# A change to a kernel

A Trainium2 kernel in raw Bass. Each change is traced through the code before it is run; then its result is given, and at the end why.

## The inputs

From the reference program:

~~~python
D_MODEL = 1024
BATCH = 1
SEQ = 1024
DEPTH = 2
DEC_BATCH = 8
DEC_SEQ = 8
PAST_LEN = 1024
PAGE_SIZE = 128
HEAD_DIM = 64
NSA_HEADS = 8
NSA_KV_HEADS = 2
NSA_GROUP = NSA_HEADS // NSA_KV_HEADS
NSA_WIDTH = NSA_HEADS * HEAD_DIM
KV_WIDTH = NSA_KV_HEADS * HEAD_DIM
NSA_COLS = NSA_WIDTH + 6 * KV_WIDTH + 3 * NSA_HEADS
RWKV_HEADS = 8
RWKV_WIDTH = RWKV_HEADS * HEAD_DIM
MIX_WIDTH = NSA_WIDTH + RWKV_WIDTH
DECAY_LORA = 64
ICLR_LORA = 64
GATE_LORA = 128
RW_COLS = 3 * RWKV_WIDTH + DECAY_LORA + ICLR_LORA + GATE_LORA
RW_SPLITS = (RWKV_WIDTH, RWKV_WIDTH + DECAY_LORA, 2 * RWKV_WIDTH + DECAY_LORA,
             3 * RWKV_WIDTH + DECAY_LORA, 3 * RWKV_WIDTH + DECAY_LORA + ICLR_LORA)
IN_COLS = NSA_COLS + RW_COLS
CMP_BLOCK = 32
CMP_STRIDE = 16
CMP_HIDDEN = 256
SEL_BLOCK = 64
SEL_TOPK = 8
N_LOCAL_BLOCKS = 2
WINDOW = 256
QUERY_BLOCK = 128
D_FF = 2752
CONV_WIDTH = 3
ROPE_THETA = 10000.0
NORM_EPS = 1e-6
GN_EPS = 64e-5
NEG_BIG = -1e30
~~~

The reference program's inputs, by name, type and shape:

~~~text
x_prompt: float32 [1, 1024, 1024]
x_sample: float32 [8, 8, 1024]
cache_kv: float32 [2, 80, 128, 4, 2, 64]
page_table: int32 [8, 8]
state_win: float32 [2, 8, 256, 2, 2, 64]
state_wkv: float32 [2, 8, 8, 64, 64]
state_shift: float32 [2, 8, 1792]
state_conv: float32 [2, 8, 2, 2752]
norm_mix: float32 [2, 1024]
w_in: float32 [2, 1024, 3096]
cmp_pe: float32 [2, 2, 32, 64]
cmp_w1: float32 [2, 2, 2048, 256]
cmp_w2: float32 [2, 2, 256, 64]
rw_mu: float32 [2, 1792]
rw_w0: float32 [2, 512]
rw_w_b: float32 [2, 64, 512]
rw_a0: float32 [2, 512]
rw_a_b: float32 [2, 64, 512]
rw_g_b: float32 [2, 128, 512]
rw_k_k: float32 [2, 512]
rw_k_a: float32 [2, 512]
rw_r_k: float32 [2, 8, 64]
rw_gn_w: float32 [2, 512]
rw_gn_b: float32 [2, 512]
w_out: float32 [2, 1024, 1024]
norm_ffn: float32 [2, 1024]
ffn_w_gate: float32 [2, 1024, 2752]
ffn_w_up: float32 [2, 1024, 2752]
ffn_conv_w: float32 [2, 3, 2752]
ffn_conv_b: float32 [2, 2752]
ffn_w_down: float32 [2, 2752, 1024]
norm_final: float32 [1024]
~~~

## The kernel

This version passes the check below. Parts that the changes do not touch are left out, as marked.

~~~python
from contextlib import ExitStack, contextmanager
import itertools
import math
import numpy as np
import concourse.bass as bass
from concourse import mybir
F32 = mybir.dt.float32
F32R = mybir.dt.float32r
I32 = mybir.dt.int32
ALU = mybir.AluOpType
ACT = mybir.ActivationFunctionType
AX = mybir.AxisListType
P = 128
# ... lines 14 to 23 left out
HD = 64
# ... lines 25 to 33 left out
SCALE = HD ** -0.5
NEG = -1e30
GROUPS = [(0, 384), (384, 384), (768, 320)]
BANK = 512
E05 = math.exp(-0.5)
_W = [("ident", P), ("ones", P), ("blk", P), ("gmask", P), ("gmask_s", P), ("lev", 6 * CH),
# ... lines 40 to 47 left out
def constants():
    c = np.zeros((P, CW), np.float32)
    def put(name, a):
        o, w = CO[name]
        a = np.asarray(a, np.float32).reshape(a.shape[0], -1)
        c[:a.shape[0], o:o + w] = a
    p = np.arange(P)
    put("ident", np.eye(P))
    put("ones", np.ones((P, P)))
    put("blk", p[:, None] // 64 == p[None, :] // 64)
# ... lines 58 to 120 left out
    for n, after in zip(nums, nums[1:] + [None]):
# ... lines 122 to 132 left out
_NUMBER = itertools.count()
class Scope(ExitStack):
# ... lines 135 to 137 left out
    def sb(self, name, shape, dt=F32, side=None):
        return self.enter_context(self.nc.sbuf_tensor(f"{name}_{next(_NUMBER)}", shape, dt, side=side))
    def place(self, base, tiles):
        out = []
        for name, shape in tiles:
            out.append(self.nc.alloc_sbuf_tensor_at(f"{name}_{next(_NUMBER)}", shape, F32, offset=base))
            base += math.prod(shape[1:]) * 4
        return out
    def shared(self, tiles):
        size = max(math.prod(shape[1:]) * 4 for _, shape, _ in tiles)
        self.sb("shared", [P, size // 4], F32, "right")
        return [self.nc.alloc_sbuf_tensor_at(f"{name}_{next(_NUMBER)}", shape, dt, offset=self.nc.sbuf_top) for name, shape, dt in tiles]
def ds(start, size):
    return bass.ds(start, size)
def bc(ap, n):
    return ap.unsqueeze(len(ap.shape)).to_broadcast([*ap.shape, n])
def mid(ap, n):
    return ap.unsqueeze(1).to_broadcast([ap.shape[0], n, ap.shape[1]])
def f32(ap):
    return ap.bitcast(F32)
CHUNK = 2
# ... lines 159 to 161 left out
UNITS = [(hp, g) for g in range(3) for hp in range(4)]
FEATURE_STEPS = 4 * len(UNITS)
AHEAD = 4
def alternate(nsa, features):
    done = 0
    for i in range(1, NSA_STEPS + 1):
        next(nsa)
        while done < FEATURE_STEPS and done * (NSA_STEPS - AHEAD) < FEATURE_STEPS * i:
            next(features)
            done += 1
    assert next(nsa, "end") == "end" and next(features, "end") == "end"
def projections(nc, ps, cst, cbuf, ptab, carried, l, first, first_in, qT, ksT, kwT, vs, vw, gate, wend, kcz, vcz, A, O, X):
    nf = len(F_ORDER)
    names = ("x_in0 x_in1 x_in2 x_in3 x_in4 g_in const_in in_misc w_in0 w_in1 w_in2 w_hi w_ready x_hi x_split squared acc_done summed sums_read rooted rs_ready rs9_ready rs9_scaled products "
             "raw_copied scaled edges mixed0 mixed raw_read sent0 sent1 shift_kept tanned "
             "n_done n_copied n_turned n_kept ta_done rotated gates_made kv_kept0 kv_kept1 kv_kept2 "
             "rk_in0 rk_in1 z_done gates_ready picked sq_ready sq_done spread cum_ready prev_ready decays ak_ready guarded kr_rooted recip_ready k_ready "
             "kkn_ready kka_ready out_ready pool_out f_kept rk_kept vec1 seed")
    with Scope(nc) as sc, stage(nc, names) as (
            block, x_in0, x_in1, x_in2, x_in3, x_in4, g_in, const_in, in_misc, w_in0, w_in1, w_in2, w_hi, w_ready, x_hi, x_split, squared, acc_done, summed, sums_read, rooted, rs_ready, rs9_ready, rs9_scaled, products,
            raw_copied, scaled, edges, mixed0, mixed, raw_read, sent0, sent1, shift_kept, tanned,
            n_done, n_copied, n_turned, n_kept, ta_done, rotated, gates_made, kv_kept0, kv_kept1, kv_kept2,
            rk_in0, rk_in1, z_done, gates_ready, picked, sq_ready, sq_done, spread, cum_ready, prev_ready, decays, ak_ready, guarded, kr_rooted, recip_ready, k_ready,
# ... lines 185 to 190 stand in the diff
        wl = sc.sb("pr_wl", [P, 2, KD * 280], F32R)
        work = sc.sb("pr_work", [P, 4 * NT])
        raw = work[:, 0:2 * NT].rearrange("p (u t) -> p u t", u=2)
        xm = work[:, 2 * NT:4 * NT].rearrange("p (u t) -> p u t", u=2)
        sq = raw
        rsm = sc.sb("pr_rsm", [P, 2, NB, NQ + 1])
        rs9 = sc.sb("pr_rs9", [P, TT])
# ... lines 198 to 203 left out
        vec = sc.sb("pr_vec", [P, 4, 4])
        vk = sc.sb("pr_vk", [P, 4])
        restart = sc.sb("pr_restart", [P, 448])
        cs = sc.sb("pr_cs", [P, TT, 64])
        kvt = sc.sb("pr_kvt", [P, 3, 256])
        tb = sc.sb("pr_tb", [P, 4, P])
# ... lines 210 to 226 stand in the diff
            i, k, kt = pieces[j]
            if i < nf:
                return w_raw[:, j % 3, :].rearrange("p (k m) -> p k m", k=KD)
            w = NSA_GROUPS[i - nf][1]
            return w_raw[:, j % 3, 0:2 * w].rearrange("p (k m) -> p k m", k=2)
        def weights(tile, i):
# ... lines 233 to 245 left out
        def load_unit(sp, n):
            hp, grp = UNITS[n]
            o, w = GROUPS[grp]
            for i, f in enumerate((hp, hp + 4)):
                sp.dma_start(f_in[:, n % 2, i, 0:w], X["xmT"][f, :, o:o + w]).then_inc(rk_in[n % 2], 16)
        def store_unit(sp, n):
            hp, grp = UNITS[n]
# ... lines 253 to 255 left out
            sp.dma_start(X["rk"][hp, :, o:o + w], f_rk[:, 0:w]).then_inc(rk_kept, 16)
            sp.wait_ge(out_ready, n + 1)
            sp.dma_start(X["arbk"][c:c + w // CH, :, hp].rearrange("c p n -> p c n"), f_out[:, 0:w // CH].rearrange("p c a t -> p c (a t)")).then_inc(f_kept, 16)
# ... lines 259 to 262 left out
        def nsa_sync(sp):
            for s in range(NSA_STEPS):
# ... lines 265 to 268 left out
                if 0 <= d < len(NSA_GROUPS) * TT:
                    n, t = divmod(d, TT)
                    m = tokens(t)
                    rows = slice(t * P, t * P + m)
                    if n < 3:
                        sp.wait_ge(rotated, 2 * d + 2)
                        dst = O["kvrows"][l, rows, 256 * n:256 * n + 256] if n < 2 else X["winr"][rows, :]
# ... lines 276 to 282 left out
        def features_sync(sp):
            for n, (hp, grp) in enumerate(UNITS):
# ... lines 285 to 299 left out
        def _(sp):
# ... lines 301 to 356 left out
        def _(pool):
            def split_piece(j):
# ... lines 359 to 368 left out
                for c in range(kt // CHUNK):
                    k, kr = slice(k0 + c * CHUNK, k0 + (c + 1) * CHUNK), slice(c * CHUNK, (c + 1) * CHUNK)
                    pool.tensor_copy(hi[:, k, :], src[:, kr, :]).then_inc(w_hi, 1)
                    pool.wait_ge(w_hi, chunk0[j] + c + 1)
                    pool.tensor_tensor(lo[:, k, :], src[:, kr, :], f32(hi[:, k, :]), ALU.subtract).then_inc(w_ready, 1)
# ... lines 374 to 379 left out
            def features_pool():
                for n, (hp, grp) in enumerate(UNITS):
# ... lines 382 to 398 left out
        def nsa_tensor(pe):
            def turn(d):
# ... lines 401 to 408 left out
                for i in range(1 if n < 3 else 2):
                    mm = pe.transpose(ps[:, b + i * P:b + i * P + m], kvt[0:m, d % 3, i * P:(i + 1) * P], cst["ident"][0:m, 0:m])
# ... lines 411 to 427 left out
        def features_tensor(pe):
            for n, (hp, grp) in enumerate(UNITS):
# ... lines 430 to 434 left out
                    pe.wait_ge(gates_ready, 2 * n)
                for half in range(2):
                    m = pe.matmul(ps[:, (5 + half) * BANK:(5 + half) * BANK + w], lora[64 * half:64 * half + 64, hp * P:(hp + 1) * P],
                                  wa[64 * half:64 * half + 64, o:o + w], start=True, stop=True)
                m.then_inc(z_done, 1)
                yield
                yield
# ... lines 442 to 452 stand in the diff
        def _(pe):
            def rows_of(i, k):
                high, low = weights(wh, i), weights(wl, i)
                bank = 3 * (i % 2)
                for j, (w, x) in enumerate(((high, xh), (high, xl), (low, xh))):
                    for b, (o, cols) in enumerate(GROUPS):
                        m = pe.matmul(ps[:, (bank + b) * BANK:(bank + b) * BANK + cols], w[:, k, :], x[:, k, o:o + cols],
# ... lines 460 to 473 left out
            for b, (o, w) in zip(sum_banks, GROUPS):
                pe.matmul(ps[:, b * BANK:b * BANK + w], cst["ones"], rs[:, o:o + w], start=True, stop=True)
            for t in range(TT):
                w = tokens(t)
                m = pe.matmul(ps[0:w, 6 * BANK + 400 + t:6 * BANK + 401 + t], rs[:, t * P:t * P + w], cst["ones"][:, 0:1], start=True, stop=True)
            m.then_inc(summed, 1)
            for i in range(2 if l == 0 else 0, nf):
# ... lines 481 to 484 left out
                if i - 3 in K_TILES:
                    q = K_TILES.index(i - 3)
                    pe.wait_ge(picked, 2)
                    pe.wait_ge(sq_ready, q + 1)
                    for g, at in enumerate(SPANS):
                        m = pe.matmul(ps[32 * g:32 * g + 32, 7 * BANK:7 * BANK + 384], pick[:, 6 - 2 * q:38 - 2 * q], sqk[:, at:at + 384], start=(q == 0), stop=(q == 3))
# ... lines 491 to 536 left out
        def features_scalar(act):
            for n, (hp, grp) in enumerate(UNITS):
# ... lines 539 to 551 left out
                act.activation(f_sw[:, 0:w], ps[:, 5 * BANK:5 * BANK + w], ACT.Sigmoid, bias=vec[:, 0, hp:hp + 1]).then_inc(gates_ready, 1)
                act.activation(a, ps[:, 6 * BANK:6 * BANK + w], ACT.Sigmoid, bias=vec[:, 1, hp:hp + 1]).then_inc(gates_ready, 1)
# ... lines 554 to 566 left out
        def _(act):
# ... lines 568 to 582 left out
            for i in range(nf):
# ... lines 584 to 601 left out
                if i == nf - 3:
                    act.wait_ge(guarded, 1)
                    act.activation(kr[0:96, :], kr[0:96, :], ACT.Sqrt).then_inc(kr_rooted, 1)
# ... lines 605 to 608 left out
        def nsa_vector(dve):
            for s in range(NSA_STEPS):
                if s < len(NSA_GROUPS) * TT:
# ... lines 612 to 614 left out
                    x = kvt[0:m, s % 3, 0:heads * HD].rearrange("p (h e d) -> p h e d", h=heads, e=2)
# ... lines 616 to 625 left out
                    dve.tensor_tensor(x1, ta, tc, ALU.subtract).then_inc(rotated, 1)
                    dve.tensor_tensor(x2, td, te, ALU.add).then_inc(rotated, 1)
                yield
        def features_vector(dve):
            def removals(n):
                hp, grp = UNITS[n]
# ... lines 632 to 635 left out
                if grp < 2:
                    dve.tensor_copy(wend[:, hp, 6 * grp:6 * grp + 6], f_w[:, CH - 1:w:CH])
                else:
                    dve.tensor_copy(wend[:, hp, 12:NCH], f_w[:, CH - 1:256:CH])
                    dve.tensor_copy(wend[:, hp, NCH:NCH + NB], f_w[:, 256 + NQ - 1:w:NQ])
                dve.wait_ge(kka_ready, n + 1)
                for e in range(2):
                    hf = slice(64 * e, 64 * e + 64)
                    m = dve.tensor_tensor(f_out[hf, 0:c, 2 + e, :], parts(f_kk[n % 2])[hf], parts(f_wi)[hf], ALU.mult)
                m.then_inc(out_ready, 1)
            for n, (hp, grp) in enumerate(UNITS):
# ... lines 647 to 659 left out
                dve.tensor_tensor(f_sw[:, 0:w], f_cum[:, 0:w], f_sw[:, 0:w], ALU.subtract).then_inc(prev_ready, 1)
# ... lines 661 to 664 left out
                dve.tensor_scalar(f_k2[:, 0:w], a, vec[:, 3, hp:hp + 1], vk[:, hp:hp + 1], ALU.mult, ALU.add).then_inc(ak_ready, 1)
# ... lines 666 to 670 left out
                dve.wait_ge(spread, n + 1)
                dve.scalar_tensor_tensor(out=kk, in0=k_in, scalar=vec[:, 2, hp:hp + 1], in1=ps[:, 7 * BANK:7 * BANK + w], op0=ALU.mult, op1=ALU.mult).then_inc(kkn_ready, 1)
# ... lines 673 to 675 left out
                for e in range(2):
                    hf = slice(64 * e, 64 * e + 64)
# ... lines 678 to 685 left out
        def _(dve):
            dve.memset(rs9[:, :], 1.0).then_inc(rs9_scaled, 1)
            dve.memset(pick[:, :], 0.0).then_inc(picked, 1)
            if l == 0:
                dve.wait_ge(g_in, 16)
                for k in range(KD):
                    dve.wait_ge(x_hi, k + 1)
                    dve.scalar_tensor_tensor(out=xl[:, k, :], in0=xr[k % 5], scalar=g[:, k:k + 1], in1=f32(xh[:, k, :]), op0=ALU.mult, op1=ALU.subtract).then_inc(x_split, 1)
# ... lines 694 to 701 left out
            dve.wait_ge(rs9_scaled, 1)
            dve.tensor_scalar(rs9[:, 0:TT - 1], ps[:, 6 * BANK + 400:6 * BANK + 400 + TT - 1], 1.0 / D, 1e-6, ALU.mult, ALU.add)
            dve.tensor_scalar(rs9[0:NS, TT - 1:TT], ps[0:NS, 6 * BANK + 400 + TT - 1:6 * BANK + 400 + TT], 1.0 / D, 1e-6, ALU.mult, ALU.add)
            for b, (o, w) in zip(sum_banks, GROUPS):
                m = dve.tensor_scalar(rs[:, o:o + w], ps[:, b * BANK:b * BANK + w], 1.0 / D, 1e-6, ALU.mult, ALU.add)
            m.then_inc(sums_read, 1)
            dve.memset(raw[:, :, 0:1], 0.0)
# ... lines 709 to 715 stand in the diff
            dve.reciprocal(rs9[:, :], rs9[:, :]).then_inc(rs9_ready, 1)
            dve.reciprocal(rs[:, :], rs[:, :]).then_inc(rs_ready, 1)
            dve.wait_ge(rs_ready, 1)
            for i, f in enumerate(F_ORDER):
                u = i % 2
                to = wa[:, :] if i == 0 else xm[:, u, :]
                dve.wait_ge(raw_copied, i + 1)
# ... lines 723 to 734 left out
                dve.tensor_tensor(to[:, 0:SEQ], raw[:, u, 0:SEQ], raw[:, u, 1:SEQ + 1], ALU.subtract)
                dve.tensor_tensor(xs, rsm[:, u, :, 0:NQ], rq, ALU.subtract).then_inc(mixed0, 1)
# ... lines 737 to 739 left out
                dve.scalar_tensor_tensor(out=xs, in0=xs, scalar=mu[:, f:f + 1], in1=rq, op0=ALU.mult, op1=ALU.add).then_inc(mixed, 1)
                dve.wait_ge(mixed, i + 1)
                dve.sem_inc(raw_read, 1)
                if i == nf - 4:
                    dve.wait_ge(sq_done, 4)
                    dve.tensor_scalar(kr[0:96, :], ps[0:96, 7 * BANK:7 * BANK + U], 1e-24, None, ALU.max).then_inc(guarded, 1)
# ... lines 746 to 755 stand in the diff
SCAN_STEPS = 19 * PAIRS
SAMPLE_STEPS = 4 + 16 * NB + 9
LEAD = 10
ROWS_IN = 16 * (PAGES + 3)
def turns(scan, sample, chunk):
    done = 0
    for i in range(1, SCAN_STEPS + 1):
        if i <= LEAD:
            next(chunk)
        next(scan)
        while done * (SCAN_STEPS - LEAD) < SAMPLE_STEPS * (i - LEAD):
            next(sample)
            done += 1
    assert next(scan, "end") == "end" and next(sample, "end") == "end" and next(chunk, "end") == "end"
def scan_with_samples(nc, ps, cst, l, first, first_in, early, early_in, rows_early_in, scan_kept, wend, kcz, vcz, qT, gate, ptab, A, O, X):
    HALF = (slice(0, 64), slice(64, 128))
    OTHER = (slice(64, 128), slice(0, 64))
# ... lines 773 to 785 left out
    with Scope(nc) as sc, stage(nc, f"{scan_names} {sample_names} {chunk_names}") as (block, *sems):
# ... lines 787 to 801 left out
        base = nc.sbuf_base
        region = sc.sb("sc_region", [P, 13600])
        kvp2, kvc, kt, ksT, wT = sc.place(base, (("sa_kvp", [P, 2, 4, 1024]), ("sa_kvc", [P, 4, 4, P]), ("sa_kt", [P, 4, 8, 64]), ("sa_ksT", [P, 2, 512]), ("sa_wT", [P, 272])))
        (_, _, eG, eAT, eCT, eXX, eys, ep1, ebkr, eUV, eGV, eyo, eAM, eS8, emasks) = sc.place(base, (
            ("sc_arbk_at", [P, 4, 4, CH]), ("sc_vT_at", [P, 4, CH]), ("sc_G", [P, 2, 4, P]), ("sc_AT", [P, 4, CH]), ("sc_CT", [P, LEVELS, 4, CH]),
            ("sc_XX", [P, 2, 4, CH]), ("sc_ys", [P, 4, CH]), ("sc_p1", [P, 4, 64]), ("sc_bkr", [P, 4, P]), ("sc_UV", [P, 2, 4, 64]), ("sc_GV", [P, 2, 4, 64]),
            ("sc_yo", [P, 4, 64]), ("sc_AM", [P, 2, 4, NB, CH]), ("sc_S8", [P, 4, NB, 64]), ("sc_masks", [P, sum(w for _, w in parts)])))
# ... lines 809 to 814 left out
        egmask, seqt, seqp = (eoff[name] for name, _ in parts)
        w1 = sc.sb("cp_w1", [P, 2, 16, 256])
        w2 = sc.sb("cp_w2", [P, 2, 2, HD])
# ... lines 818 to 840 left out
        vc = sc.sb("sa_vc", [64, 2, HD])
# ... lines 842 to 855 left out
        o2 = sc.sb("sa_o", [64, 2, HD])
# ... lines 857 to 899 left out
        def chunk_tensor(pe):
# ... lines 901 to 907 left out
            for h in range(4):
                pe.transpose(ps[:, BC + h * P:BC + (h + 1) * P], earbk[:, h, 2:4, :].rearrange("p a t -> p (a t)"), cst["ident"])
            for h in range(4):
                for e in range(2):
                    o = BD + e * 256 + h * 64
                    m = pe.matmul(ps[OTHER[e], o:o + 64], evT[:, h, :], cst["ident"][:, 64 * e:64 * e + 64], start=True, stop=True)
# ... lines 914 to 1022 left out
        def chunk_vector(dve):
# ... lines 1024 to 1067 left out
            for h, b in enumerate((BA, BD, BC, BB)):
# ... lines 1069 to 1071 left out
                dve.tensor_tensor(eS8[:, h], eS8[:, h], bc(wend[:, h, NCH:NCH + NB], 64), ALU.mult).then_inc(e_s_ready, 1)
# ... lines 1073 to 1098 left out
        def scan_tensor(pe):
            pe.wait_ge(zeroed, 1)
            for p in range(PAIRS):
                u = p % 2
                for s in range(2):
# ... lines 1104 to 1124 left out
                    for h in range(4):
                        pe.transpose(ps[:, tb + h * P:tb + (h + 1) * P], arbk[:, u, s, h, 2:4, :].rearrange("p a t -> p (a t)"), cst["ident"])
                    for h in range(4):
                        for e in range(2):
                            o = vb + e * 256 + h * 64
                            m = pe.matmul(ps[OTHER[e], o:o + 64], vT[:, u, s, h, :], cst["ident"][:, 64 * e:64 * e + 64], start=True, stop=True)
# ... lines 1131 to 1338 left out
        def sample_tensor(pe):
# ... lines 1340 to 1342 left out
            for c in range(NB + 1):
                u = c % 2
                kvp, wk, kn, wn = kvp2[:, u], wk2[:, u], kn2[:, u], wn2[:, u]
                for i in range(2):
# ... lines 1347 to 1354 left out
                    for kg in (2 * i, 2 * i + 1):
                        for n in range(4):
                            o = (4 + kg) * BANK + n * P
                            m = pe.transpose(ps[:, o:o + P], kvc[:, n, kg, :], cst["ident"])
                    m.then_inc(k_turned, 1)
                    yield
                for kv in range(2):
                    for half in range(2):
                        b = (4 + 2 * kv + half) * BANK
                        for part in range(2):
# ... lines 1365 to 1372 left out
                            if c == 0 and kv == 0 and half == 0 and part == 0:
                                pe.wait_ge(weighed, 32)
                                for n in range(4):
                                    m = pe.matmul(ps[:, BD + n:BD + n + 1], wsum[:, n * P:(n + 1) * P], cst["ones"][:, 0:1], start=True, stop=True)
# ... lines 1377 to 1379 left out
                if c < NB:
                    pe.wait_ge(row_in[u], ROWS_IN * (c // 2 + 1))
                    for e in range(2):
                        pe.wait_ge(hid_ready, 4 * c + e + 1)
                        for n in range(4):
                            o = (4 + e) * BANK + n * P
                            m = pe.transpose(ps[:, o:o + P], kvp[:, n, e * 512 + 256:e * 512 + 384], cst["ident"])
                        m.then_inc(sel_turned, 1)
                    pe.wait_ge(hid_ready, 4 * c + 3)
                    for n in range(2):
                        pe.transpose(ps[:, BC + n * P:BC + (n + 1) * P], wk[:, n, 0:P], cst["ident"])
                    pe.transpose(ps[:, BC + 256:BC + 264], wn[:, 0:P], cst["ident"][0:8, 0:8])
                    pe.transpose(ps[:, BC + 264:BC + 272], kn[:, 0:P], cst["ident"][0:8, 0:8]).then_inc(win_turned, 1)
# ... lines 1393 to 1426 left out
                pe.transpose(ps[0:64, BC + 320:BC + 384], pg[:, 1:65], cst["ident"][0:64, 0:64])
                for n in range(2):
                    pe.transpose(ps[:, BC + n * 64:BC + n * 64 + 64], sw[:, n * P:(n + 1) * P], cst["ident"][0:64, 0:64])
                pe.transpose(ps[0:8, BC + 128:BC + 192], sw[:, 256:264], cst["ident"][0:64, 0:64]).then_inc(p_turned, 1)
# ... lines 1431 to 1437 left out
                for n in range(2):
                    for g in range(2):
                        pe.matmul(oo[g], pwT[:, n, 32 * g:32 * g + 32], wk[:, n, P + g * HD:P + (g + 1) * HD], start=(n == 0), stop=False)
                for g in range(2):
                    m = pe.matmul(oo[g], pwT[0:8, 2, 32 * g:32 * g + 32], wn[:, P + g * HD:P + (g + 1) * HD], start=False, stop=True)
# ... lines 1443 to 1447 left out
                for n in range(8):
                    pe.transpose(ps[:, BA + n * 64:BA + n * 64 + 64], s_[:, n * P:(n + 1) * P], cst["ident"][0:64, 0:64])
                pe.transpose(ps[0:8, BB:BB + 64], s_[:, 1024:1032], cst["ident"][0:64, 0:64]).then_inc(s_turned, 1)
# ... lines 1451 to 1453 left out
                for n in range(8):
                    e, pp = n // 4, n % 4
                    for g in range(2):
                        pe.matmul(oo[g], pT[:, n, 32 * g:32 * g + 32], kvp[:, pp, e * 512 + 384 + g * HD:e * 512 + 384 + (g + 1) * HD], start=(n == 0), stop=False)
                for g in range(2):
                    m = pe.matmul(oo[g], pT[0:8, 8, 32 * g:32 * g + 32], kn[:, P + g * HD:P + (g + 1) * HD], start=False, stop=True)
# ... lines 1460 to 1533 left out
        def sample_vector(dve):
            step = Chain(dve, chain_sem)
            dve.memset(pg[:, :], 0.0)
            dve.memset(kcz[:, :], 0.0)
            dve.memset(vcz[:, :], 0.0)
# ... lines 1539 to 1546 left out
            step(dve.tensor_reduce(gsel[:, :, :].rearrange("p b c -> p (b c)"), gv, AX.X, ALU.add))
            yield
            for c in range(NB + 1):
# ... lines 1550 to 1567 left out
                if c == NB:
                    for g in range(2):
                        hf = slice(64 * g, 64 * g + 64)
                        dve.tensor_copy(kcz[hf, hf], ps[hf, BD:BD + 64])
                        dve.tensor_copy(vcz[hf, hf], ps[hf, BD + 64:BD + 128]).then_inc(kc_kept, 1)
# ... lines 1573 to 1578 left out
                step(dve.tensor_reduce(st[:, 0:1], ps[0:64, BD + 256:BD + 319], AX.X, ALU.max))
# ... lines 1580 to 1592 left out
                step(dve.tensor_reduce(im[:, :], pg[:, 1:69].rearrange("p (s c) -> p s c", c=4), AX.X, ALU.add))
# ... lines 1594 to 1606 left out
                for e in range(2):
                    dve.tensor_tensor_reduce(out=s_[:, e * 512:(e + 1) * 512].rearrange("p (s t) -> p s t", s=16),
                                             in0=ps[0:64, (4 + e) * BANK:(5 + e) * BANK].rearrange("p (s t) -> p s t", s=16),
                                             in1=bc(sel[:, 0, 0:16], 32), scale=-SCALE, scalar=3e38, op0=ALU.add, op1=ALU.min, accum_out=st[:, 8 + e:9 + e])
                step(dve.tensor_tensor_reduce(out=s_[:, 1024:1032], in0=s_[:, 1024:1032], in1=sel[:, 0, 16:17].to_broadcast([64, 8]), scale=-SCALE,
                                              scalar=3e38, op0=ALU.add, op1=ALU.min, accum_out=st[:, 10:11]))
                dve.tensor_reduce(st[:, 12:13], st[:, 8:11], AX.X, ALU.min).then_inc(s_masked, 1)
# ... lines 1614 to 1657 left out
        def _(sp):
# ... lines 1659 to 1699 left out
        def _(pe):
            turns(scan_tensor(pe), sample_tensor(pe), chunk_tensor(pe))
        @block.scalar
        def _(act):
            turns(scan_scalar(act), sample_scalar(act), chunk_scalar(act))
        @block.vector
        def _(dve):
            turns(scan_vector(dve), sample_vector(dve), chunk_vector(dve))
        @block.gpsimd
        def _(pool):
            turns(scan_pool(pool), sample_pool(pool), chunk_pool(pool))
FPART = 8
class WeightRing:
# ... lines 1713 to 1719 left out
    def borrow(self, tiles):
        out, o = [], self.base
        for name, shape in tiles:
            out.append(self.nc.alloc_sbuf_tensor_at(f"{name}_{next(_NUMBER)}", shape, F32, offset=o))
            o += math.prod(shape[1:]) * 4
        assert o <= self.base + 4 * KD * P * 4
        return out
FF_ORDER = (*range(FF - 2), FF - 1, FF - 2)
# ... lines 1728 to 1743 left out
def load_weights(sp, ring, l, j, A):
    kind, n, f0, kt = dense_products()[j]
    if kind == "both":
        for c, w in ((0, A["w_gate"]), (HD, A["w_up"])):
            sp.dma_start(ring.raw[:, j % ring.RAW, :, c:c + HD], w[l, n, :, :, 0:HD]).then_inc(ring.w_in[j % ring.RAW], 16)
# ... lines 1749 to 1755 left out
    elif f0 + kt == FF:
        for half in range(2):
            sp.dma_start(ring.raw[HD * half:HD * half + HD, j % ring.RAW, kt - 1, :], A["w_down"][l, n, 0:HD, FF - 1, :]).then_inc(ring.w_in[j % ring.RAW], 16)
# ... lines 1759 to 1782 left out
def blend(attention, compressed, output, first=False):
    done_c = done_o = 0
    for i in range(ATTENTION_STEPS):
        if first:
            next(attention)
            assert not 1 <= i <= len(ITEMS) or done_c >= 7 * (T_ORDER.index(ITEMS[i - 1][0]) + 1) or ITEMS[i - 1][2]
        for _ in range(2 if i < 6 else 1):
            if done_c < COMPRESSED_STEPS:
                next(compressed)
                done_c += 1
        while done_o * (ATTENTION_STEPS - 6 - OUTPUT_FROM) < OUTPUT_STEPS * min(i + 1 - OUTPUT_FROM, ATTENTION_STEPS - 6 - OUTPUT_FROM):
            next(output)
            done_o += 1
        if not first:
            next(attention)
        if 0 <= i < len(ITEMS):
            assert done_c >= 7 * (T_ORDER.index(ITEMS[i][0]) + 1) or ITEMS[i][2]
    assert next(attention, "end") == "end" and next(compressed, "end") == "end" and next(output, "end") == "end"
def prompt_mixing(nc, ps, cst, l, early, early_in, rows_early_in, scan_kept, home, ring, mixT, kcz, vcz, qT, ksT, kwT, vs, vw, gate, A, X):
# ... lines 1802 to 1806 left out
    with Scope(nc) as sc, stage(nc, f"{attention_names} {compressed_names} {output_names}") as (block, *sems):
# ... lines 1808 to 1825 left out
        sc.sb("cm_apart", [P, (home + EARLY_AT - nc.sbuf_base) // 32 * 8])
        assert nc.sbuf_base == home + EARLY_AT
# ... lines 1828 to 1854 left out
        def attention_sync(sp):
            for _ in range(ATTENTION_STEPS):
                yield
        def attention_tensor(pe):
            def scores(i):
# ... lines 1860 to 1865 left out
                for g in range(2):
                    b, hf = score_bank(i, g), slice(64 * g, 64 * g + 64)
# ... lines 1868 to 1876 left out
            def transposes(i):
                n = ITEMS[i][4]
                for g in range(2):
# ... lines 1880 to 1883 left out
                    for a in range(n):
                        m = pe.transpose(ps[:, b + a * P:b + (a + 1) * P], s[:, i % LAG, g, a * P:(a + 1) * P], cst["ident"])
                    m.then_inc(turned, 1)
            def values(i):
# ... lines 1888 to 1890 left out
                if br and r == 0:
# ... lines 1892 to 1894 left out
                    pe.matmul(ps[:, OUTB:OUTB + BANK], vcz[:, :], ptc[:, k, :], start=True, stop=False)
# ... lines 1896 to 1938 left out
        def attention_vector(dve):
            step = Chain(dve, chain_a)
            def mask(i):
# ... lines 1942 to 1947 left out
                for g in range(2):
# ... lines 1949 to 1956 left out
                    else:
                        dve.tensor_tensor_reduce(out=x.rearrange("p (s d) -> p s d", d=64), in0=ps[:, b:b + w].rearrange("p (s d) -> p s d", d=64),
                                                 in1=bc(selm[:, t, g, 2 * a:2 * (a + n)], 64), scale=-SCALE, scalar=3e38,
# ... lines 1960 to 1990 left out
        def compressed_sync(sp):
            for _ in range(COMPRESSED_STEPS):
                yield
        def compressed_tensor(pe):
            for k, t in enumerate(T_ORDER):
                if k:
                    pe.wait_ge(ptc_kept, k)
                for r in range(R4):
                    m = pe.matmul(ps[:, CB + r * P:CB + (r + 1) * P], qT[:, r, t * P:(t + 1) * P], kcz[:, :], start=True, stop=True)
# ... lines 2000 to 2003 left out
                for r in range(R4):
                    m = pe.transpose(ps[:, CB + r * P:CB + (r + 1) * P], cg[:, r * P:(r + 1) * P], cst["ident"])
# ... lines 2006 to 2021 left out
        def compressed_vector(dve):
            step = Chain(dve, chain_c)
            dve.memset(pgb[:, :, :], 0.0).then_inc(padded, 1)
            for k, t in enumerate(T_ORDER):
                yield
                if k == 0:
                    dve.wait_ge(early_in, early_count)
                    dve.tensor_copy(identr[:, :], cst["ident"]).then_inc(causal_ready, 1)
# ... lines 2030 to 2035 left out
                dve.tensor_reduce(m8[:, 0, :], heads(cs), AX.X, ALU.max).then_inc(c_max, 1)
# ... lines 2037 to 2039 left out
                step(dve.tensor_reduce(m8[:, 1, :], heads(cs), AX.X, ALU.add))
# ... lines 2041 to 2043 left out
                dve.tensor_tensor(heads(cs), heads(cs), bc(m8[:, 1, :], 64), ALU.mult).then_inc(p_ready, 1)
                yield
                dve.wait_ge(p_ready, k + 1)
                step(dve.tensor_reduce(pgb[:, :, 1:65], cs[:, :].rearrange("p (r g c) -> p g c r", r=R4, g=2), AX.X, ALU.add))
                step(dve.tensor_reduce(im[:, :, :], pgb[:, :, 1:65].rearrange("p g (s c) -> p g s c", c=4), AX.X, ALU.add))
                step(dve.tensor_tensor(im[:, :, :], im[:, :, :], pgb[:, :, 0:61:4], ALU.add))
                step(dve.tensor_tensor(im[:, :, :], im[:, :, :], mid(K["keep"][:, t * 16:(t + 1) * 16], 2), ALU.mult))
                step(dve.tensor_tensor(im[:, :, :], im[:, :, :], mid(K["add"][:, t * 16:(t + 1) * 16], 2), ALU.add))
# ... lines 2052 to 2061 left out
        def compressed_pool(pool):
            for k, t in enumerate(T_ORDER):
                yield
                pool.wait_ge(c_max, k + 1)
                pool.tensor_tensor(heads(cs), heads(cs), bc(m8[:, 0, :], 64), ALU.subtract).then_inc(c_sub, 1)
# ... lines 2067 to 2071 left out
                pool.tensor_tensor(heads(cg), heads(cs), bc(gate[:, t * 24:t * 24 + 8], 64), ALU.mult).then_inc(gated, 1)
# ... lines 2073 to 2091 left out
        def output_tensor(pe):
            for i in range(TT + 2 + 3):
                if i < TT:
# ... lines 2095 to 2097 left out
                    for hp in range(4):
                        m = pe.matmul(ps[0:n, OB + 8 * i:OB + 8 * i + 8], rk[:, hp, i * P:i * P + n], rk8[:, hp, :], start=(hp == 0), stop=(hp == 3))
# ... lines 2100 to 2102 left out
            for j in range(TT):
# ... lines 2104 to 2114 left out
                for hp in range(4):
                    m = pe.transpose(ps[:, OB + hp * P:OB + hp * P + n], o[0:n, hp * P:(hp + 1) * P], cst["ident"][0:n, 0:n])
# ... lines 2117 to 2120 left out
            for r in range(R4):
                m = pe.transpose(ps[:, OB + r * NS:OB + (r + 1) * NS], os_[:, r * P:(r + 1) * P], cst["ident"][0:NS, 0:NS])
# ... lines 2123 to 2157 left out
        def output_vector(dve):
            step = Chain(dve, chain_o)
            def scale(j):
                n = tokens(j)
                dve.tensor_tensor(heads(y[0:n, j, :]), heads(y[0:n, j, :]), bc(var[0:n, j, :], HD), ALU.mult).then_inc(scaled_y, 1)
            step(dve.memset(var[:, :, :], 1.0))
            for i in range(TT + 2):
                if i < TT:
                    n = tokens(i)
                    dve.wait_ge(y_in[i], 16)
                    step(dve.tensor_reduce(mean[0:n, i, :], heads(y[0:n, i, :]), AX.X, ALU.add))
                    dve.tensor_scalar(mean[0:n, i, :], mean[0:n, i, :], 1.0 / HD, None, ALU.mult).then_inc(mean_ready, 1)
                if 0 <= i - 2:
# ... lines 2171 to 2173 left out
                    dve.tensor_reduce(var[0:n, j, :], heads(sq[0:n, j % 2, :]), AX.X, ALU.add).then_inc(summed_y, 1)
                yield
            dve.wait_ge(summed_y, TT)
            dve.tensor_scalar(var[:, :, :], var[:, :, :], 1.0 / HD, 64e-5, ALU.mult, ALU.add).then_inc(var_ready, 1)
# ... lines 2178 to 2198 left out
        def output_pool(pool):
            step = Chain(pool, chain_p)
            def weigh(j, part):
# ... lines 2202 to 2215 left out
                step(pool.tensor_tensor(heads(vj), heads(vj), bc(bonus[0:n, j, :], HD), ALU.mult))
            for i in range(TT + 2):
                if i < TT:
                    n = tokens(i)
                    pool.wait_ge(mean_ready, i + 1)
                    pool.tensor_tensor(heads(y[0:n, i, :]), heads(y[0:n, i, :]), bc(mean[0:n, i, :], HD), ALU.subtract).then_inc(centred, 1)
# ... lines 2222 to 2235 left out
        def _(sp):
# ... lines 2237 to 2254 left out
        def _(pe):
            blend(attention_tensor(pe), compressed_tensor(pe), output_tensor(pe), first=True)
        @block.scalar
        def _(act):
            blend(attention_scalar(act), compressed_scalar(act), output_scalar(act), first=True)
        @block.vector
        def _(dve):
            blend(attention_vector(dve), compressed_vector(dve), output_vector(dve), first=True)
        @block.gpsimd
        def _(pool):
            blend(attention_pool(pool), compressed_pool(pool), output_pool(pool), first=True)
def dense_layer(nc, ps, cst, l, ring, mixT, mixl, home, carried, A, O, X):
# ... lines 2267 to 2273 left out
    with Scope(nc) as sc, stage(
            nc, "x_in0 x_in1 stored0 stored1 g_in conv_in sent w_hi w_ready products taken mix_hi mix_split added x_hi x_split squared acc_done summed sums_read "
                "rooted rs_ready gate_scaled edges conv0 conv1 conv_done silu_done weighed h_done h_hi h_split zeroed normed spread copied third_added third_squared third_summed gained", ring.w_in) as (
            block, x_in0, x_in1, stored0, stored1, g_in, conv_in, sent, w_hi, w_ready, products, taken, mix_hi, mix_split, added, x_hi, x_split, squared, acc_done, summed, sums_read,
            rooted, rs_ready, gate_scaled, edges, conv0, conv1, conv_done, silu_done, weighed, h_done, h_hi, h_split, zeroed, normed, spread, copied, third_added, third_squared, third_summed, gained):
# ... lines 2279 to 2287 left out
        before = sc.sb("de_before", [P, FF, NB, 2])
        co = sc.sb("de_co", [P, FF, NB + 1, 2])
        r9 = sc.sb("de_r9", [P, 16])[:, 0:TT]
        sc.sb("de_apart", [P, (home - nc.sbuf_base) // 32 * 8])
        assert nc.sbuf_base == home
# ... lines 2293 to 2299 left out
        def _(sp):
# ... lines 2301 to 2343 left out
        def _(pool):
            for j, (kind, n, f0, kt) in enumerate(jobs):
# ... lines 2346 to 2349 left out
                for i in range(kt // CHUNK):
                    k = slice(i * CHUNK, (i + 1) * CHUNK)
                    pool.tensor_copy(hi[:, k, :], raw[:, k, :]).then_inc(w_hi, 1)
                    pool.wait_ge(w_hi, chunks[j] + i + 1)
                    pool.tensor_tensor(lo[:, k, :], raw[:, k, :], f32(hi[:, k, :]), ALU.subtract).then_inc(w_ready, 1)
        @block.tensor
        def _(pe):
            def sums():
                for i, (o, w) in enumerate(GROUPS):
                    b = (5 + i) * BANK
                    m = pe.matmul(ps[:, b:b + w], cst["ones"], rs[:, o:o + w], start=True, stop=True)
# ... lines 2361 to 2388 left out
            if last:
                for t in range(TT):
# ... lines 2391 to 2393 left out
                    m = pe.matmul(ps[0:w, 7 * BANK + 400 + t:7 * BANK + 401 + t], rs[:, t * P:t * P + w], cst["ones"][:, 0:1], start=True, stop=True)
                m.then_inc(summed, 1)
                pe.wait_ge(rs_ready, 2)
                for t in range(TT):
                    w = min(P, NT - t * P)
                    o = (5 + t // 3) * BANK + t % 3 * P
                    m = pe.transpose(ps[:, o:o + w], r9[0:w, t:t + 1].to_broadcast([w, P]), cst["ident"][0:w, 0:w])
                m.then_inc(spread, 1)
        @block.scalar
        def _(act):
# ... lines 2404 to 2406 left out
            for j, (kind, n, f0, kt) in enumerate(jobs):
# ... lines 2408 to 2416 left out
                elif kind == "down" and f0 == closing:
# ... lines 2418 to 2442 left out
                    if last and n == KD - 1:
                        act.wait_ge(sums_read, 2)
                        act.activation(r9[:, :], r9[:, :], ACT.Sqrt).then_inc(rooted, 1)
                        act.wait_ge(spread, 1)
                        act.copy(rs[:, 384:768], ps[:, 6 * BANK:6 * BANK + 384])
                        act.copy(rs[:, 768:NT], ps[:, 7 * BANK:7 * BANK + 320]).then_inc(copied, 1)
                elif kind in ("up", "both"):
                    rows, q = slice(0, HD if kind == "both" else P), FF_ORDER.index(n)
                    act.wait_ge(conv_done, q + 1)
                    act.activation(c[rows, :], c[rows, :], ACT.Silu).then_inc(silu_done, 1)
# ... lines 2453 to 2455 left out
                    act.copy(hh[rows, n - f0, :], h[rows, :]).then_inc(h_hi, 1)
        @block.vector
        def _(dve):
            def square(n, done, x, gain):
                if x is not None:
                    dve.wait_ge(x_hi, done + n + 1)
                    dve.scalar_tensor_tensor(out=xl[:, n, :], in0=x, scalar=gain[:, n:n + 1], in1=f32(xh[:, n, :]), op0=ALU.mult, op1=ALU.subtract).then_inc(x_split, 1)
# ... lines 2463 to 2478 left out
            dve.memset(co[HD:P, FF - 1, :, :], 0.0)
            dve.memset(ge[:, 0:2], 0.0).then_inc(zeroed, 1)
            dve.memset(r9[:, :], 1.0).then_inc(zeroed, 1)
            for k in range(KD):
                dve.wait_ge(mix_hi, k + 1)
                dve.tensor_tensor(mixl[:, k, :], mixT[:, k, :], f32(mixh[:, k, :]), ALU.subtract).then_inc(mix_split, 1)
# ... lines 2485 to 2487 left out
            for j, (kind, n, f0, kt) in enumerate(jobs):
                bank = 3 * (j % 2)
                if kind in ("out", "down"):
# ... lines 2491 to 2512 left out
                    elif shut:
# ... lines 2514 to 2520 left out
                        if thirds:
# ... lines 2522 to 2527 left out
                            dve.wait_ge(spread, 1)
# ... lines 2529 to 2533 left out
                if kind in ("gate", "both"):
                    pr, q = slice(0, HD if kind == "both" else P), FF_ORDER.index(n)
# ... lines 2536 to 2562 left out
                if kind in ("up", "both"):
                    pr, up = (slice(0, HD), slice(HD, P)) if kind == "both" else (slice(0, P), slice(0, P))
# ... lines 2565 to 2572 left out
                    dve.tensor_tensor(low, h[pr, :], f32(hh[pr, n - f0, :]), ALU.subtract).then_inc(h_split, 1)
# ... lines 2574 to 2577 left out
def ahead_of_mixing(nc, home):
    out, base = [], home + EARLY_AT
    for name, shape in (("cm_const", [P, MIX_WIDTH]), ("ro_rk", [P, 4, NT]), ("ro_ga", [P, NT]), ("ro_rk8", [P, 4, 8])):
        out.append(nc.alloc_sbuf_tensor_at(name, shape, F32, offset=base))
        base += math.prod(shape[1:]) * 4
    assert base <= home + EARLY_AT + 8192 * 4
    return out
def ahead_of_scan(nc, home):
    arbk = nc.alloc_sbuf_tensor_at("sc_arbk", [P, 4, 4, CH], F32, offset=home)
    vT = nc.alloc_sbuf_tensor_at("sc_vT", [P, 4, CH], F32, offset=home + 16 * CH * 4)
# ... lines 2588 to 2593 left out
def between_layers(nc, home):
    size = KD * NT * 4
    xh, xl = (nc.alloc_sbuf_tensor_at(n, [P, KD, NT], F32R, offset=home + i * size) for i, n in enumerate(("xh", "xl")))
    return xh, xl, nc.alloc_sbuf_tensor_at("rs", [P, NT], F32, offset=home + 2 * size)
def trunk(nc, A, O, X):
    with ExitStack() as top:
        pst = top.enter_context(nc.psum_tensor("ps", [P, 8 * BANK], F32))
        ps = pst[:, :]
        cbuf = top.enter_context(nc.sbuf_tensor("cbuf", [P, 3 * P], F32))
        ptab = top.enter_context(nc.sbuf_tensor("ptab", [1, NB * PAGES], I32))
        cst = {n: cbuf[:, i * P:(i + 1) * P] for i, n in enumerate(("ident", "ones", "blk"))}
        early_in, rows_early_in, scan_kept, first_in = (top.enter_context(nc.semaphore(n)) for n in ("early_in", "rows_early_in", "scan_kept", "first_in"))
        for l in range(L):
            with Scope(nc) as mixed:
# ... lines 2608 to 2612 left out
                kcz = mixed.sb("kcz", [P, P])
                vcz = mixed.sb("vcz", [P, P])
# ... lines 2615 to 2687 left out
    X = {n: nc.dram_tensor(f"scr_{n}", s, F32, kind="Internal").ap() for n, s in SCRATCH.items()}
# ... lines 2689 to 2709 left out
~~~

## The check

Each version is built for the chip and then run in the instruction-level simulator with its race detector on. The run must end, and the outputs must be finite and agree with the reference within bounds. A version can fail by a data race, a semaphore race, a deadlock, NaN or inf, wrong values, a read of memory that it has not written, or a refusal by the build. The simulator fills memory that was never written with NaN and refuses most reads of bytes that still belong to an earlier tile.

## Change 1, to the kernel above

~~~diff
--- before.py
+++ after.py
@@ -185,6 +185,9 @@
             kkn_ready, kka_ready, out_ready, pool_out, f_kept, rk_kept, vec1, seed):
         x_in, w_in, sent, kv_kept, rk_in = (x_in0, x_in1, x_in2, x_in3, x_in4), (w_in0, w_in1, w_in2), (sent0, sent1), (kv_kept0, kv_kept1, kv_kept2), (rk_in0, rk_in1)
         xh, xl, rs = carried
+        bottom = nc.sbuf_base
+        def reduced_at(name, shape, at):
+            return nc.alloc_sbuf_tensor_at(f"{name}_{next(_NUMBER)}", shape, F32R, offset=at)
         sc.sb("pr_carried", [P, CARRIED])
         w_raw = sc.sb("pr_raw", [P, 3, KD * P])
         wh = sc.sb("pr_wh", [P, 2, KD * 280], F32R)
@@ -210,17 +213,23 @@
         U = 384
         f_sw, f_cum, f_w, f_wi, f_pw, f_a0, f_a1, f_kk0, f_kk1, f_rk = (work[:, n * U:(n + 1) * U] for n in range(10))
         f_a, f_kk = (f_a0, f_a1), (f_kk0, f_kk1)
+        k2_at = nc.sbuf_base
         f_k2 = sc.sb("pr_k2", [P, U])
         kr = sc.sb("pr_kr", [P, U])
         pick = f_k2[:, 0:38]
-        wide23 = sc.sb("pr_wide", [P, 2 * P])
-        wide = (kcz[:, :], vcz[:, :], wide23[:, 0:P], wide23[:, P:2 * P])
+        wide23 = sc.sb("pr_wide", [P, 2 * P], F32R)
+        wide01 = reduced_at("pr_wide01", [P, 2 * P], bottom - 2 * P * 4)
+        wide = (wide01[:, 0:P], wide01[:, P:2 * P], wide23[:, 0:P], wide23[:, P:2 * P])
+        heads_at = sc.sb("pr_heads", [P, 8])
+        lower = sc.sb("pr_lower", [P, 1])
+        kr_hi, kr_two = reduced_at("pr_kr_hi", [P, U], k2_at), reduced_at("pr_kr_two", [P, U], k2_at + U * 4)
         f_in = sc.sb("pr_in", [P, 2, 2, U])
         f_out = sc.sb("pr_out", [P, 6, 4, CH])
         sqk = f_out[:, :, :, :].rearrange("p c a t -> p (c a t)")[:, 0:NT]
         xr = (xm[:, 0, :], xm[:, 1, :], wa[:, :], sqk, f_in[:, :, :, :].rearrange("p u i t -> p (u i t)")[:, 0:NT])
         K_TILES = [F_ORDER.index(hp + 4) for hp in range(4)]
         SPANS = (0, 384, NT - 384)
+        SPAN_ROWS = (0, 32, 64)
         pieces = [(i, 0, KD) for i in range(nf)] + [(nf + n, k, 2) for n in range(len(NSA_GROUPS)) for k in range(0, KD, 2)]
         chunk0 = [KD // CHUNK * i for i in range(nf)] + [KD // CHUNK * nf + n for n in range(len(pieces) - nf + 1)]
         def raw_piece(j):
@@ -442,11 +451,11 @@
                 if n:
                     pe.wait_ge(kkn_ready, n)
                 else:
-                    pe.wait_ge(picked, 6)
-                    pe.wait_ge(recip_ready, 1)
+                    pe.wait_ge(picked, 7)
+                    pe.wait_ge(recip_ready, 3)
                 at, c0 = 32 * grp, o - SPANS[grp]
-                pe.matmul(ps[:, 7 * BANK:7 * BANK + w], wide[hp][at:at + 8, :],
-                          kr[at:at + 8, c0:c0 + w], start=True, stop=True).then_inc(spread, 1)
+                pe.matmul(ps[:, 7 * BANK:7 * BANK + w], wide[hp][at:at + 16, :],
+                          kr_two[at:at + 16, c0:c0 + w], start=True, stop=True).then_inc(spread, 1)
                 yield
                 yield
         @block.tensor
@@ -709,7 +718,13 @@
             if l == 0:
                 dve.wait_ge(const_in, 32)
             dve.wait_ge(picked, 1)
+            dve.tensor_copy(pick[:, 14:16], cst["blk"][:, 63:65])
             dve.tensor_copy(pick[:, 6:8], cst["blk"][:, 63:65]).then_inc(picked, 1)
+            for at in SPAN_ROWS:
+                rows, own, next8 = slice(at, at + 16), slice(at, at + 8), slice(at + 8, at + 16)
+                dve.tensor_reduce(lower[at:at + 32, :], cst["ident"][at:at + 32, next8], AX.X, ALU.add)
+                m = dve.scalar_tensor_tensor(out=heads_at[rows, :], in0=cst["ident"][rows, own], scalar=-1.0, in1=cst["ident"][rows, next8], op0=ALU.mult, op1=ALU.subtract)
+            m.then_inc(picked, 1)
             dve.wait_ge(in_misc, 96)
             dve.tensor_scalar(vk[:, :], vec[:, 3, :], -1.0, 1.0, ALU.mult, ALU.add).then_inc(vec1, 1)
             dve.wait_ge(rooted, 1)
@@ -746,10 +761,16 @@
                 if i == nf - 2:
                     dve.wait_ge(kr_rooted, 1)
                     dve.reciprocal(kr[0:96, :], kr[0:96, :]).then_inc(recip_ready, 1)
+                    dve.wait_ge(recip_ready, 1)
+                    dve.tensor_copy(kr_hi[0:96, :], kr[0:96, :]).then_inc(recip_ready, 1)
+                    dve.wait_ge(recip_ready, 2)
+                    dve.scalar_tensor_tensor(out=kr_two[0:96, :], in0=f32(kr_hi[0:96, :]), scalar=lower[0:96, :], in1=kr[0:96, :], op0=ALU.mult, op1=ALU.subtract).then_inc(recip_ready, 1)
                 if 3 <= i < 7:
-                    for at in (0, 32, 64):
+                    if i == 3:
+                        dve.wait_ge(picked, 3)
+                    for at in SPAN_ROWS:
                         hp = i - 3
-                        m = dve.tensor_copy(wide[hp][at:at + 8, :].rearrange("p (h c) -> p h c", c=HD), bc(cst["ident"][at:at + 8, at + 2 * hp:at + 2 * hp + 2], HD))
+                        m = dve.tensor_copy(wide[hp][at:at + 16, :].rearrange("p (h c) -> p h c", c=HD), bc(heads_at[at:at + 16, 2 * hp:2 * hp + 2], HD))
                     m.then_inc(picked, 1)
             alternate(nsa_vector(dve), features_vector(dve))
 PAIRS = NCH // 2
~~~

### Trace

1. Hunks in order.
- Hunk 1: saves `bottom = nc.sbuf_base` before `pr_carried`, and adds the helper `reduced_at`, which places an F32R tensor at a fixed offset.
- Hunk 2: saves `k2_at`. `pr_wide` becomes F32R. `wide01` is placed at `bottom - 1024` in place of `kcz`/`vcz`. New tensors are `heads_at` [P,8] and `lower` [P,1]. `kr_hi` lies over `f_k2` and `kr_two` over `kr`.
- Hunk 3: PE waits become `picked` 7 and `recip_ready` 3. The spread matmul into bank 7 takes 16 rows of F32R operands.
- Hunk 4: a second pair of ones goes into `pick[:, 14:16]`, `lower` and `heads_at` are built, and there is one more `picked` increment.
- Hunk 5: two more DVE instructions follow the reciprocal, `wait_ge(picked, 3)` is added at i == 3, and the wide copies span 16 rows.

2. `pick` geometry. The sum matmul uses `pick[:, 6 - 2 * q:38 - 2 * q]`, 32 columns. For q = 0 the slice is 6:38, and the ones at 6,7 and 14,15 give output rows 0,1 and 8,9. For q = 1 (4:36) they give 2,3 and 10,11. For q = 3 (0:32) they give 6,7 and 14,15. After four accumulations rows 0..7 hold the eight head sums and rows 8..15 repeat them. Rows 16..31 are zero. The pattern repeats at 32 and 64. All 96 rows are written, as `ps[0:96, ...]` needs.

3. Constants, at = 32. `lower[32:64]` sums `ident[32:64, 40:48]`: 1 on rows 40..47 and 0 elsewhere. `heads_at[32:48]` is `ident[32:48, 32:40] * -1 - ident[32:48, 40:48]`: row 32+j has -1 in column j, and so does row 40+j. At = 0 and 64 behave alike, the last `lower` slice being 64:96. Starts are 0, 32, 64, and both tensor inputs share the quadrant. On layer 0 `const_in` 32 stands before these reads; the `blk` read beside them already uses the same buffer `cbuf` behind that wait.

4. Arithmetic. `kr_two = kr_hi * lower - kr`. On rows 0..7 that is -kr, rounded on the F32R write. On rows 8..15 it is hi - kr, the negated remainder. `wide[hp]` carries -1 for heads 2hp and 2hp+1 on both row groups, 64 columns each, from `bc(heads_at[at:at + 16, 2 * hp:2 * hp + 2], HD)` with shape [16, 2, 64], matching `p (h c)`. The product is hi + (kr - hi), so both signs cancel and the split restores most of fp32 precision. Could rows 16..31 bring infinities? They are max(0, 1e-24), root 1e-12, reciprocal 1e12, then 0 * 1e12 - 1e12, finite; the matmul takes only `at:at + 16` anyway.

5. Counting `picked`. The pick memset gives 1, the 6:8 copy 2, the last `heads_at` instruction 3, and the wide copies for i = 3, 4, 5, 6 give 4, 5, 6, 7. The PE wait of 7 is met exactly. PE's earlier `wait_ge(picked, 2)` must cover both pick copies, but only the second increments. The Trainium skill page on PSUM states that VectorE's queue is strict FIFO, and the uncounted copy stands first, on the same engine and with disjoint columns. The count 2 therefore covers it. Every shown increment comes from DVE, so another source cannot satisfy the wait.

6. Same-engine dependencies. The skill's VectorE page warns that its pipeline drain does not make a read after write safe without a semaphore. Does each new read have one? The `pick` memset is followed by `wait_ge(picked, 1)`. `heads_at` is read after `wait_ge(picked, 3)`, on the last of its writers. `lower` is read at i == nf - 2, behind that same wait, and each `lower` write precedes the counted instruction. `kr` is read after `wait_ge(recip_ready, 1)`, and `kr_hi` after `wait_ge(recip_ready, 2)`. All are covered.

7. `recip_ready` goes 1, 2, 3 and PE waits for 3, so PE reads `kr_two` after its last write. PE waits only at n = 0, and later units never see `kr_two` rewritten in the printed lines. Any other waiter in left-out lines cannot be examined.

8. Overlays. `f_k2` is 384 * 4 = 1536 bytes, a multiple of 32, and `kr` follows immediately, so `k2_at + U * 4` is `kr`. Does writing `kr_hi` destroy `pick` while PE still reads it? At i == nf - 4 DVE passes `wait_ge(sq_done, 4)`, all four square products, and `kr_hi` comes at nf - 2. Later `f_k2` writes come from DVE in features, behind DVE's own `wait_ge(mixed, i + 1)` at i = nf - 1, whose increment sits on a DVE instruction after the `kr_two` one, so the read of `kr_hi` is complete. Writing `kr_two` over `kr` keeps identical element addresses; with two tensor inputs the two-port mode is excluded, so no half-ahead write occurs. ScalarE's root of `kr` is closed by `kr_rooted`.

9. `wide01` at `bottom - 1024`. `kcz` and `vcz` are 512 bytes each, allocated in succession, so the two together are 1024 bytes. Whether anything was allocated between `vcz` and this stage lies in left-out lines (after 2615). If nothing was, the overlay is those two, whose contents are zeroed by `dve.memset(kcz[:, :], 0.0)` and its twin in the later stage. Nothing printed puts another tensor there, so no fault can be derived.

10. Matmul legality. Both operands are F32R, K = 16 at start partition 0, 32 or 64, both starting at the same partition, and M = 128 into full bank 7 partitions. Widths are 384 or 320, at most 512. For grp 2, c0 = 768 - (1088 - 384) = 64, and 64 + 320 = 384 fits `kr_two`. Operands are written as F32R: `tensor_copy` into `wide`, `scalar_tensor_tensor` into `kr_two`, the latter already the form used for `xl`. The Trainium skill does not forbid F32R at a row tile.

11. Space. Growth is `heads_at` 32 bytes and `lower` 4 bytes (perhaps padded). The total cannot be formed from the printed lines.

12. Weighing. Counts, signs, row duplication and overlay lifetimes all close. The riskiest new access is the F32R write to `wide01` at `bottom - 1024`; the successive `kcz`/`vcz` allocations support it, while the left-out allocations leave some doubt. Next is `kr_hi` over `pick`, closed by `dve.wait_ge(sq_done, 4)`. The forecast is a pass.

Verdict before the run: it passes the check (chance of passing: 82 in 100).

### Result

The version passed the check. It also gave the right result on a Trainium2 chip.

## Why change 1 passed

A near version read memory that it had not written, or went out of bounds:

~~~text
RuntimeError: Attempt to read data for sbuf tensor pr_lower_33 (id: 50) accessed memory that's partially uninitialized
~~~

From that version to this one:

~~~diff
--- before.py
+++ after.py
@@ -723,5 +723,5 @@
             for at in SPAN_ROWS:
                 rows, own, next8 = slice(at, at + 16), slice(at, at + 8), slice(at + 8, at + 16)
-                dve.tensor_reduce(lower[rows, :], cst["ident"][rows, next8], AX.X, ALU.add)
+                dve.tensor_reduce(lower[at:at + 32, :], cst["ident"][at:at + 32, next8], AX.X, ALU.add)
                 m = dve.scalar_tensor_tensor(out=heads_at[rows, :], in0=cst["ident"][rows, own], scalar=-1.0, in1=cst["ident"][rows, next8], op0=ALU.mult, op1=ALU.subtract)
             m.then_inc(picked, 1)
~~~

The place most easily broken is `lower`, a [P, 1] tensor that nothing else printed writes. Its reader covers 96 partitions: `dve.scalar_tensor_tensor(out=kr_two[0:96, :], ..., scalar=lower[0:96, :], ...)`. `SPAN_ROWS` is (0, 32, 64), so `tensor_reduce(lower[at:at + 32, :], cst["ident"][at:at + 32, next8], ...)` writes rows 0..31, 32..63 and 64..95, exactly the 96 read.

The near version reduced only into `lower[rows, :]`, 16 rows each: 0..15, 32..47, 64..79. Rows 16..31, 48..63 and 80..95 stayed unwritten, and the message names `pr_lower` as "partially uninitialized". Only the 48 unwritten rows of `lower` differ, so the cause is pinned. The deciding rule comes from the check and the message: a `scalar=` operand's read of never-written bytes is refused, although PE later takes only rows `at:at + 16` of `kr_two`.

Writing 32 rows keeps the meaning: in rows at+16..at+31 the columns at+8..at+15 of the identity are zero, so `lower` is 0 there. `heads_at` is safe with 16 rows, because the wide copies read only `heads_at[at:at + 16, ...]`. `wait_ge(picked, 3)` at i == 3 stands before both readers.

The trace in hindsight. Step 3 decided it, with "the last `lower` slice being 64:96", though it never set this against the read of `lower[0:96, :]`; step 12 ranked the `wide01` overlay as riskiest instead. Step 4 omits one fact without a false value: `lower` must be written on rows 16..31 too. Steps 7, 9 and 11 rested on left-out lines: other waiters on `recip_ready`, allocations between `vcz` and the stage, and the space total; the pass and the chip result settle that none of them breaks this version.

To carry over. When a per-partition scalar is built in slices and read over one wide partition range, add up the written rows against the reader's whole range, including rows whose results are never used.
